# A change to a kernel

A Trainium2 kernel in raw Bass for eight cores. Each change is traced through the code before it is run; then its result is given, and at the end why.

## The inputs

From the reference program:

~~~python
D_MODEL = 1024
BATCH = 4
SEQ = 8192
DEPTH = 1
CHUNK = 64
MIX_WIDTH = D_MODEL
CONV_WIDTH = MIX_WIDTH // 2
CONV_GROUPS = 8
CONV_K = 3
GMLP_WIDTH = MIX_WIDTH - CONV_WIDTH
GMLP_HEADS = 8
GMLP_HEAD_DIM = GMLP_WIDTH // GMLP_HEADS
GMLP_BLOCK = 128
D_FF = 4 * D_MODEL
IN_PROJ = 3 * CONV_WIDTH + 2 * GMLP_WIDTH
EPS = 1e-6
kernel_name = "hybrid_conv_gmlp_parallel_block"
def setup_inputs(seed: int = 0) -> dict:
    key = jax.random.key(seed)
    ks = jax.random.split(key, 16)
    f32 = jnp.float32
    nrm = lambda k, shape, scale: (jax.random.normal(k, shape, f32) * scale)
    return {
        "x": jax.random.normal(ks[0], (BATCH, SEQ, D_MODEL), f32),
        "norm1_g": 1.0 + nrm(ks[1], (DEPTH, D_MODEL), 0.02),
        "w_in": nrm(ks[2], (DEPTH, D_MODEL, IN_PROJ), D_MODEL ** -0.5),
        "conv_w": nrm(ks[3], (DEPTH, CONV_WIDTH, CONV_K), CONV_K ** -0.5),
        "gmlp_ln_g": 1.0 + nrm(ks[4], (DEPTH, GMLP_WIDTH), 0.02),
        "gmlp_ln_b": nrm(ks[5], (DEPTH, GMLP_WIDTH), 0.02),
        "gmlp_ws": nrm(ks[6], (DEPTH, GMLP_HEADS, GMLP_BLOCK, GMLP_BLOCK), GMLP_BLOCK ** -0.5),
        "gmlp_bs": 1.0 + nrm(ks[7], (DEPTH, GMLP_HEADS, GMLP_BLOCK), 0.02),
        "out_norm_conv_g": 1.0 + nrm(ks[8], (DEPTH, CONV_WIDTH), 0.02),
        "out_norm_gmlp_g": 1.0 + nrm(ks[9], (DEPTH, GMLP_WIDTH), 0.02),
        "w_out": nrm(ks[10], (DEPTH, MIX_WIDTH, D_MODEL), MIX_WIDTH ** -0.5),
        "norm2_g": 1.0 + nrm(ks[11], (DEPTH, D_MODEL), 0.02),
        "w_up": nrm(ks[12], (DEPTH, D_MODEL, D_FF), D_MODEL ** -0.5),
        "w_down": nrm(ks[13], (DEPTH, D_FF, D_MODEL), D_FF ** -0.5),
        "final_g": 1.0 + nrm(ks[14], (D_MODEL,), 0.02),
    }
~~~

## The kernel

This version passes the check below. Parts that the changes do not touch are left out, as marked.

~~~python
import contextlib
import numpy as np
import concourse.bass as bass
import concourse.mybir as mybir
from concourse.bass_utils import run_bass_kernel_spmd
F32 = mybir.dt.float32
BF16 = mybir.dt.bfloat16
ALU = mybir.AluOpType
AF = mybir.ActivationFunctionType
NCORES = 8
D = 1024
SEQ = 8192
BATCH = 4
TOK = SEQ * BATCH // NCORES
MT = 512
NMT = TOK // MT
NGRP = NMT // 2
EPS = 1e-6
NPRM = 52
HW = 32
ENGS = ("pe", "act", "dve", "pool", "sp")
class Op:
    __slots__ = ("eng", "fn", "dma_key", "deps", "needs_inc", "sem", "semval", "waits", "idx", "dur", "seq",
                 "slack", "nbytes", "preds", "succs", "npred", "ready_t", "start", "finish", "bl", "prio")
    def __init__(self, eng, fn, dma_key, idx, dur):
        self.eng = eng
# ... lines 27 to 29 left out
        self.dur = dur
# ... lines 31 to 35 left out
class Sched:
# ... lines 37 to 41 left out
    def add(self, eng, fn, reads=(), writes=(), dma_key=None, dur=None, n=512, nbytes=0, prio=1, seq=False,
            slack=0.0):
# ... lines 44 to 54 left out
        op.seq = seq
        op.slack = slack
        op.nbytes = nbytes
# ... lines 58 to 165 left out
    def resolve(self):
        for op in self.ops:
# ... lines 168 to 174 left out
            op.waits = list(need.values())
# ... lines 176 to 184 left out
    def assign(self, eng_sems, dma_sems):
        cnt = {e: 0 for e in ENGS}
        dcnt = {}
        for op in self.ops:
# ... lines 189 to 192 left out
            elif op.needs_inc:
                cnt[op.eng] += 1
                op.sem = eng_sems[op.eng]
                op.semval = cnt[op.eng]
        self.final_dma = dict(dcnt)
    def emit(self, eng, e):
        waited = {}
        for op in self.by_eng[eng]:
            best = {}
            for d in op.waits:
                key = id(d.sem)
                if d.semval > best.get(key, (None, 0))[1]:
                    best[key] = (d.sem, d.semval)
            for key, (sem, val) in best.items():
                if waited.get(key, 0) >= val:
                    continue
                e.wait_ge(sem, val)
                waited[key] = val
# ... lines 211 to 215 left out
def build_program():
    nc = bass.Bass("TRN2", target_bir_lowering=False)
    S = Sched()
    xT = nc.dram_tensor("xT", [NMT, 128, 8 * MT], F32, kind="ExternalInput").ap()
    xh = nc.dram_tensor("xh", [128, 8, HW], F32, kind="ExternalInput").ap()
    prm_d = nc.dram_tensor("prm", [128, NPRM], F32, kind="ExternalInput").ap()
    bsf_d = nc.dram_tensor("bsf", [128, 4, 128], F32, kind="ExternalInput").ap()
    wst_d = nc.dram_tensor("wst", [128, 8, 128], F32, kind="ExternalInput").ap()
    w_in = nc.dram_tensor("w_in", [D, 2560], F32, kind="ExternalInput").ap()
# ... lines 225 to 227 left out
    oT = nc.dram_tensor("oT", [NMT, 128, 8 * MT], F32, kind="ExternalOutput").ap()
    def cut(w):
        return w.rearrange("(k p) n -> p k n", p=128)
    pieces = [(cut(w_in[:, 2048:2560]), 512), (cut(w_in[:, 0:1024]), 1024), (cut(w_in[:, 1024:2048]), 1024),
# ... lines 232 to 234 left out
        pieces.append((cut(w_down[1024 * p:1024 * (p + 1), :]), 1024))
    NPIECE = len(pieces)
    es = contextlib.ExitStack()
    with es:
        def sb(name, shape, dt):
            return es.enter_context(nc.sbuf_tensor(name, shape, dt))
        X = [sb(f"X{i}", [128, 8, MT], F32) for i in range(3)]
# ... lines 242 to 283 stand in the diff
            return v
        def alloc_bank():
            return nxt("bank", 7)
        SBANK = 7
        def pe_group(bank, mms, reads, seq=True, slack=0.0, gate=()):
            def fn(e, mms=mms):
                ins = None
                for (o, l, r, st, sp) in mms:
                    ins = e.matmul(o, lhsT=l, rhs=r, start=st, stop=sp)
                return ins
            dur = sum(0.0025 + max(r.shape[-1], 96) / 2400.0 for (_o, _l, r, _a, _b) in mms)
            banks = bank if isinstance(bank, list) else [bank]
            S.add("pe", fn, reads=reads, writes=[("ps", b) for b in banks] + list(gate), dur=dur, seq=seq, slack=slack)
        def wk(slot, qs=(0, 1, 2, 3)):
            return [("W", slot)] + [("Wq", slot, q) for q in qs]
        def cast_part(i, q, dst, src, nb):
            S.add("pool", lambda e: e.dma_start(out=dst, in_=src), writes=[("Wq", i % 4, q)],
                  dma_key=("cast", i, q), nbytes=nb, seq=True)
        def cast_quarter(i, q):
            src, n = pieces[i]
            cast_part(i, q, RING[i % 4][:, :, 256 * q:256 * (q + 1)], src[:, :, 256 * q:256 * (q + 1)], 4 * 128 * 2048)
        def load_piece(i):
            src, n = pieces[i]
            slot = i % 4
            S.add("pool", lambda e: e.dma_start(out=RING[slot][:, :, 0:n], in_=src), writes=wk(slot),
                  dma_key=("cast", i), nbytes=4 * 128 * 8 * n, seq=True)
        def load_x(m, reads=()):
            xb = m % 3
            for j in range(4):
                src = xT[m, :, 2 * MT * j:2 * MT * (j + 1)].rearrange("p (k t) -> p k t", k=2)
                S.add("sp", lambda e, src=src, j=j: e.dma_start(out=X[xb][:, 2 * j:2 * j + 2, :], in_=src),
                      reads=list(reads), writes=[("X", xb, 2 * j), ("X", xb, 2 * j + 1)], dma_key=("xl", xb, j),
                      nbytes=4 * 128 * 2 * MT)
        def store_x(m, j, lo=0, hi=MT, tag=None):
            xb = m % 3
            dst = oT[m].rearrange("p (k t) -> p k t", k=8)[:, 2 * j:2 * j + 2, lo:hi]
            keys = [("X", xb, 2 * j), ("X", xb, 2 * j + 1)] if tag is None else [("Xh", 2 * j, tag), ("Xh", 2 * j + 1, tag)]
            S.add("sp", lambda e: e.dma_start(out=dst, in_=X[xb][:, 2 * j:2 * j + 2, lo:hi]),
                  reads=keys, writes=[("out", m, j, tag)],
                  dma_key=("xs", xb if tag is None else 3 + tag, j), nbytes=4 * 128 * 2 * (hi - lo))
        def rstd_from_ms(out_ap, in_ap, reads, wkey, n):
            S.add("act", lambda e: e.activation(out=out_ap, in_=in_ap, func=AF.Ln, bias=EPST[:, :], scale=1.0),
# ... lines 326 to 334 stand in the diff
                else:
                    qi = nxt("sqf", 2)
                    sq, skey = SQF[qi], ("SQF", qi)
                S.add("act", lambda e, c=c, sq=sq: e.activation(out=sq[:, :], in_=src[:, c, :], func=AF.Square),
# ... lines 339 to 365 stand in the diff
            pe_group(SBANK, [(PS[SBANK][:, 0:HW], ONESD[:, :], SQH[:, k, :], k == 0, k == 7) for k in range(8)],
                     reads=[("VH", 0), ("const",)], seq=False, slack=1.0)
            rstd_from_ms(RSH, PS[SBANK][:, 0:HW], [("ps", SBANK)], ("YB", 1), HW)
            for k in range(8):
                S.add("dve", lambda e, k=k: e.scalar_tensor_tensor(
                    out=HH[:, k, :], in0=XH[:, k, :], scalar=pcol(G1, k), in1=RSH,
                    op0=ALU.mult, op1=ALU.mult),
                    reads=[("YB", 0), ("YB", 1), ("const",)], writes=[("VH", 1)], n=HW)
        def halo_z(hc):
            WBC, WXU = RING[1], RING[2]
            mms = []
# ... lines 377 to 382 left out
                    mms.append((PS[SBANK][:, 2 * HW * c2 + HW:2 * HW * (c2 + 1)],
                                WXU[:, k, c * 128:(c + 1) * 128], HH[:, k, :], k == 0, k == 7))
            pe_group(SBANK, mms, reads=[("VH", 1)] + wk(1, (2 + hc,)) + wk(2, (hc,)))
            psv = PS[SBANK][:, 0:4 * HW].rearrange("p (c j) -> p c j", c=2)
            S.add("act", lambda e: e.activation(out=CH[:, 2 * hc:2 * hc + 2, :], in_=psv[:, :, 0:HW], func=AF.Identity),
                  reads=[("ps", SBANK)], writes=[("CH", hc), ("YB", 2)], n=64)
            S.add("dve", lambda e: e.tensor_tensor(
# ... lines 390 to 400 stand in the diff
                for k in range(8):
                    pe_group(banks, [(PS[banks[t]][:, :], HT[:, hm, k, t * 128:(t + 1) * 128], WV[:, k, 0:512],
                                      k == 0, k == 7) for t in range(4)],
                             reads=[("HT", hm, k), ("Wq", 0, k // 4)])
            for u in range(2):
                for t in (2 * u, 2 * u + 1):
                    bank = banks[t]
                    if m > 0:
# ... lines 409 to 421 stand in the diff
                S.add("dve", lambda e, ts=ts: e.tensor_scalar(out=LNM[:, ts, 0], in0=LNS[:, 0, ts],
                                                              scalar1=1.0 / 512.0, scalar2=None, op0=ALU.mult),
                      reads=skeys, writes=[mkey], n=2)
                S.add("dve", lambda e, ts=ts: e.tensor_tensor(out=LNS[:, 2, ts], in0=LNM[:, ts, 0],
                                                              in1=LNM[:, ts, 0], op=ALU.mult),
                      reads=[mkey], writes=[("LNS", 2, u)], n=2)
                S.add("dve", lambda e, ts=ts: e.scalar_tensor_tensor(
# ... lines 429 to 444 stand in the diff
                               "B": (RING[1], 0, 1, c // 2)}[which]
            bank = alloc_bank()
            pe_group(bank, [(PS[bank][:, :], W[:, k, off + c * 128:off + (c + 1) * 128], HT[:, hm, k, :],
                             k == 0, k == 7) for k in range(8)],
# ... lines 449 to 500 stand in the diff
                for t in range(4):
# ... lines 502 to 531 stand in the diff
                out=X[xb][:, dc, :], in0=PS[bank][:, :], in1=X[xb][:, dc, :], op=ALU.add),
                reads=[("ps", bank), ("X", xb, dc)], writes=[("X", xb, dc)])
        def out_proj(m):
            xb, mm_ = m % 3, m % 2
            WO = RING[3]
            for dc in range(8):
                bank = alloc_bank()
# ... lines 539 to 542 left out
        def ffn_up(m, p, gate=()):
            hm = m % 2
            slot = (4 + 2 * p) % 4
            WU = RING[slot]
            for fc in range(8):
                bank = alloc_bank()
# ... lines 549 to 576 stand in the diff
            xb, hm = m % 3, m % 2
            slot_w = (5 + 2 * p) % 4
            WD = RING[slot_w]
            HM = MT // 2
# ... lines 581 to 591 stand in the diff
                    S.add("act", lambda e, dc=dc, lo=lo, hi=hi: e.activation(
                        out=VS[:, dc, :], in_=X[xb][:, dc, lo:hi], func=AF.Square),
                        reads=[("Xh", dc, hf)], writes=[("VS", dc)], n=HM)
# ... lines 595 to 601 stand in the diff
                        out=X[xb][:, k, lo:hi], in0=X[xb][:, k, lo:hi], scalar=pcol(GF, k), in1=RS[rs][:, 0:HM],
                        op0=ALU.mult, op1=ALU.mult),
                        reads=[("Xh", k, hf), ("RS", rs), ("const",)], writes=[("Xh", k, hf)], n=HM + 40)
                for j in range(4):
                    store_x(m, j, lo, hi, hf)
# ... lines 607 to 687 stand in the diff
                    continue
                ffn_up(mB, p)
                idx = 8 + 2 * p
                if idx < NPIECE:
                    load_piece(idx)
# ... lines 693 to 699 stand in the diff
                    load_x(mB + 2)
                ffn_down(mB, p)
                idx = 9 + 2 * p
                if idx < NPIECE:
# ... lines 704 to 711 stand in the diff
        dma_sems = {k: es.enter_context(nc.semaphore("dma_" + "_".join(str(x) for x in k))) for k in dma_keys}
        S.assign(eng_sems, dma_sems)
        block = es.enter_context(nc.Block())
        @block.tensor
        def _(e):
            S.emit("pe", e)
        @block.scalar
        def _(e):
            S.emit("act", e)
        @block.vector
        def _(e):
            S.emit("dve", e)
        @block.gpsimd
        def _(e):
            S.emit("pool", e)
        @block.sync
        def _(e):
# ... lines 729 to 749 left out
    bs = f(inp["gmlp_bs"][0])
# ... lines 751 to 766 left out
        xh = np.zeros((HW, D), np.float32)
# ... lines 768 to 786 left out
~~~

## The check

Each version is built for the chip and then run in the instruction-level simulator with its race detector on. The run must end, and the outputs must be finite and agree with the reference within bounds. A version can fail by a data race, a semaphore race, a deadlock, NaN or inf, wrong values, a read of memory that it has not written, or a refusal by the build. The simulator fills memory that was never written with NaN and refuses most reads of bytes that still belong to an earlier tile. The race detector takes semaphore waits and drains, with what follows from them, as order. Queue order serves between TensorE's matmuls and transposes, except in the row-tile case below; on another engine it does not order a compute instruction's write after an earlier compute instruction's read, whatever the distance. It also counts as data races, when nothing orders them, two engines on one PSUM bank and 32-partition quadrant, reads included; two matmuls from different row tiles of one tiling mode into one bank and quadrant; and two Pool instructions in which different Q7 cores both read or both write the same 16 partitions, the cores being counted from each operand's start partition. A wait on an engine's compute instruction covers its earlier compute instructions. Most reads of SBUF or PSUM bytes last written under another tensor's name are refused, padding included.

## Change 1, to the kernel above

~~~diff
--- before.py
+++ after.py
@@ -242,42 +242,44 @@
         HT = sb("HT", [128, 2, 8, MT], BF16)
         SQF = [sb(f"SQF{i}", [128, MT], F32) for i in range(2)]
         SACC = [sb(f"SACC{i}", [128, MT], F32) for i in range(2)]
-        SSUM = sb("SSUM", [128, MT], BF16)
-        RS = [sb(f"RS{i}", [128, MT], F32) for i in range(3)]
-        Z = sb("Z", [128, 4, MT + 2], F32)
-        CT = [sb(f"CT{i}", [128, MT], F32) for i in range(2)]
+        SSUM = [sb(f"SSUM{i}", [128, MT], BF16) for i in range(2)]
+        RS = [sb(f"RS{i}", [128, MT], F32) for i in range(2)]
+        RSF = [sb(f"RSF{i}", [128, MT], F32) for i in range(2)]
+        R2 = [sb(f"R2{i}", [128, MT], F32) for i in range(2)]
+        MS = [sb(f"MS{i}", [128, MT], F32) for i in range(2)]
+        Z = [sb(f"Z{i}", [128, MT + 2], F32) for i in range(2)]
+        ZT = sb("ZT", [128, 4, 2], F32)
         YA = sb("YA", [128, 4, MT], F32)
-        T2 = [sb(f"T2{i}", [128, MT], F32) for i in range(2)]
         YB = sb("YB", [128, 4, MT], F32)
         VH = sb("VH", [128, 4, MT], BF16)
         ATY = sb("ATY", [128, 16 * MT], BF16)
-        RL = [sb(f"RL{i}", [128, MT], F32) for i in range(3)]
+        RL = [sb(f"RL{i}", [128, MT], F32) for i in range(4)]
         RING = [sb(f"RING{i}", [128, 8, 1024], BF16) for i in range(4)]
         PRM = sb("PRM", [128, NPRM], F32)
         BIAS = sb("BIAS", [128, 4, 128], F32)
         WST = sb("WST", [128, 8, 128], BF16)
         ONESD = sb("ONESD", [128, 128], BF16)
         ONESE = sb("ONESE", [128, 128], BF16)
+        ONE1 = sb("ONE1", [128, 64], BF16)
         EPST = sb("EPST", [128, 1], F32)
+        LNE = sb("LNE", [128, 2, 4], F32)
         LNS = sb("LNS", [128, 3, 4], F32)
         LNM = sb("LNM", [128, 4, 2], F32)
         LNR = sb("LNR", [128, 4], F32)
         LNB = sb("LNB", [128, 4], F32)
         PS = [es.enter_context(nc.psum_tensor(f"PS{i}", [128, MT], F32)) for i in range(8)]
-        BSF = YA[:, 0, :].rearrange("p (c i) -> p c i", c=4)
         XH = YB[:, 0, 0:8 * HW].rearrange("p (k j) -> p k j", k=8)
         RSH = YB[:, 1, 0:HW]
         CH = YB[:, 2, 0:4 * HW].rearrange("p (c j) -> p c j", c=4)
         ZH = YB[:, 3, 0:4 * HW].rearrange("p (c j) -> p c j", c=4)
         SQH = VH[:, 0, 0:8 * HW].rearrange("p (k j) -> p k j", k=8)
         HH = VH[:, 1, 0:8 * HW].rearrange("p (k j) -> p k j", k=8)
-        ONE1 = VH[:, 2, 0:64]
         AT = ATY[:].rearrange("p (f t) -> p f t", f=8)
         YN = ATY[:].rearrange("p (m e t) -> p m e t", m=2, e=8)
         G1, G2, GF, GCONV, GGM, GLN, BLN, CW = 0, 8, 16, 24, 28, 32, 36, 40
         def pcol(base, k):
             return PRM[:, base + k:base + k + 1]
-        state = {"bank": 0, "sacc": 0, "sqf": 0, "rs": 0, "ct": 0, "t2": 0, "rl": 0}
+        state = {"bank": 0, "sacc": 0, "sqf": 0, "rs": 0, "rl": 0, "ss": 0, "z": 0}
         def nxt(name, n):
             v = state[name]
             state[name] = (v + 1) % n
@@ -326,9 +328,10 @@
                   reads=reads + [("const",)], writes=[wkey], n=n + 90)
             S.add("act", lambda e: e.activation(out=out_ap, in_=out_ap, func=AF.Exp, scale=-0.5),
                   reads=[wkey], writes=[wkey], n=n)
-        def rms_stats(src, src_keys, n, ones, gate=()):
+        def sum_squares(src, src_keys, n, ones, gate=()):
             ai = nxt("sacc", 2)
-            acc, akey, tkey = SACC[ai], ("SACC", ai), ("SSUM",)
+            si = nxt("ss", 2)
+            acc, akey, tkey = SACC[ai], ("SACC", ai), ("SSUM", si)
             for c in range(n):
                 if c == 0:
                     sq, skey = acc, akey
@@ -339,27 +342,58 @@
                       reads=[src_keys[c]] + list(gate), writes=[skey])
                 if c == 0:
                     continue
-                dst, dkey = (SSUM, tkey) if c == n - 1 else (acc, akey)
+                dst, dkey = (SSUM[si], tkey) if c == n - 1 else (acc, akey)
                 S.add("dve", lambda e, sq=sq, dst=dst: e.tensor_tensor(
                     out=dst[:, :], in0=acc[:, :], in1=sq[:, :], op=ALU.add),
                     reads=[akey, skey], writes=[dkey])
-            pe_group(SBANK, [(PS[SBANK][:, :], ones[:, :], SSUM[:, :], True, True)],
+            pe_group(SBANK, [(PS[SBANK][:, :], ones[:, :], SSUM[si][:, :], True, True)],
                      reads=[tkey, ("const",)], seq=False, slack=0.4)
-            slot = nxt("rs", 3)
-            rstd_from_ms(RS[slot][:, :], PS[SBANK][:, :], [("ps", SBANK)], ("RS", slot), MT)
-            return slot
-        def normalize(out_fn, src_fn, gbase, n, slot, in_keys, out_keys):
+            return si
+        def normalize(out_fn, src_fn, gbase, n, rs, rskey, in_keys, out_keys):
             for k in range(n):
                 S.add("dve", lambda e, k=k: e.scalar_tensor_tensor(
-                    out=out_fn(k), in0=src_fn(k), scalar=pcol(gbase, k), in1=RS[slot][:, :],
+                    out=out_fn(k), in0=src_fn(k), scalar=pcol(gbase, k), in1=rs[:, :],
                     op0=ALU.mult, op1=ALU.mult),
-                    reads=[in_keys[k], ("RS", slot), ("const",)], writes=[out_keys[k]], n=MT + 40)
-        def x_norm(m, gbase, gate=()):
+                    reads=[in_keys[k], rskey, ("const",)], writes=[out_keys[k]], n=MT + 40)
+        def gain_cast(m, gbase, k, eng, gate=()):
+            xb, hm = m % 3, m % 2
+            if eng == "act":
+                S.add("act", lambda e: e.activation(out=HT[:, hm, k, :], in_=X[xb][:, k, :], func=AF.Identity,
+                                                    scale=pcol(gbase, k)),
+                      reads=[("X", xb, k), ("const",)] + list(gate), writes=[("HT", hm, k)], n=MT + 110)
+            else:
+                S.add("dve", lambda e: e.tensor_scalar(out=HT[:, hm, k, :], in0=X[xb][:, k, :],
+                                                       scalar1=pcol(gbase, k), scalar2=None, op0=ALU.mult),
+                      reads=[("X", xb, k), ("const",)] + list(gate), writes=[("HT", hm, k)], dur=0.45)
+        def norm1(m, engs="aaaaaaaa", gate=()):
             xb, hm = m % 3, m % 2
             xk = [("X", xb, k) for k in range(8)]
-            slot = rms_stats(X[xb], xk, 8, ONESD, gate)
-            normalize(lambda k: HT[:, hm, k, :], lambda k: X[xb][:, k, :], gbase, 8, slot, xk,
-                      [("HT", hm, k) for k in range(8)])
+            for k in range(8):
+                gain_cast(m, G1, k, "act" if engs[k] == "a" else "dve", gate)
+            si = sum_squares(X[xb], xk, 8, ONESD, gate)
+            rs = nxt("rs", 2)
+            S.add("act", lambda e: e.activation(out=RS[rs][:, :], in_=PS[SBANK][:, :], func=AF.Ln, bias=EPST[:, :],
+                                                scale=1.0),
+                  reads=[("ps", SBANK), ("const",)], writes=[("RS", rs)], n=MT + 90)
+            S.add("act", lambda e: e.activation(out=MS[hm][:, :], in_=PS[SBANK][:, :], func=AF.Identity,
+                                                bias=EPST[:, :], scale=1.0),
+                  reads=[("ps", SBANK), ("const",)], writes=[("MS", hm)], n=MT + 90)
+            S.add("act", lambda e: e.activation(out=R2[hm][:, :], in_=RS[rs][:, :], func=AF.Exp, scale=-1.0),
+                  reads=[("RS", rs)], writes=[("R2", hm)])
+            pe_group(SBANK, [(PS[SBANK][:, HW * t:HW * (t + 1)], SSUM[si][:, 128 * t:128 * (t + 1)],
+                              ONESD[:, 0:HW], True, True) for t in range(4)],
+                     reads=[("SSUM", si), ("const",)], seq=False, slack=0.4)
+            psv = PS[SBANK][:, 0:4 * HW].rearrange("p (t j) -> p t j", t=4)
+            S.add("dve", lambda e: e.tensor_scalar(out=LNE[:, hm, :], in0=psv[:, :, 0], scalar1=EPS,
+                                                   scalar2=EPS * EPS, op0=ALU.mult, op1=ALU.add),
+                  reads=[("ps", SBANK)], writes=[("LNE", hm)], n=4)
+        def norm2(m):
+            xb, hm = m % 3, m % 2
+            xk = [("X", xb, k) for k in range(8)]
+            for k in range(8):
+                gain_cast(m, G2, k, "act")
+            sum_squares(X[xb], xk, 8, ONESD)
+            rstd_from_ms(RSF[hm][:, :], PS[SBANK][:, :], [("ps", SBANK)], ("RSF", hm), MT)
         def halo_norm():
             S.add("act", lambda e: e.activation(out=SQH, in_=XH, func=AF.Square),
                   reads=[("YB", 0)], writes=[("VH", 0)], n=256)
@@ -390,11 +424,16 @@
                 out=ZH[:, 2 * hc:2 * hc + 2, :], in0=psv[:, :, HW:2 * HW], in1=CH[:, 2 * hc:2 * hc + 2, :],
                 op=ALU.mult),
                 reads=[("ps", SBANK), ("CH", hc), ("YB", 2)], writes=[("ZH", hc), ("YB", 3)], n=64)
-            S.add("dve", lambda e: e.tensor_copy(out=Z[:, 2 * hc:2 * hc + 2, 0:2],
+            S.add("dve", lambda e: e.tensor_copy(out=ZT[:, 2 * hc:2 * hc + 2, :],
                                                  in_=ZH[:, 2 * hc:2 * hc + 2, HW - 2:HW]),
-                  reads=[("ZH", hc), ("YB", 3)], writes=[("Z", 2 * hc), ("Z", 2 * hc + 1)], n=4)
+                  reads=[("ZH", hc), ("YB", 3)], writes=[("ZT", 2 * hc), ("ZT", 2 * hc + 1)], n=4)
+        def vhat(m):
+            if m % 2 == 0:
+                return VH, [("VH", t) for t in range(4)]
+            return YN[:, 1, 4:8, :], [("ATY", 12 + t) for t in range(4)]
         def stage1_v(m):
             hm = m % 2
+            vh, vk = vhat(m)
             WV = RING[0]
             banks = [alloc_bank() for _t in range(4)]
             if m == 0:
@@ -409,13 +448,12 @@
                         pe_group(bank, [(PS[bank][:, :], HT[:, hm, k, t * 128:(t + 1) * 128], WV[:, k, 0:512],
                                          k == 0, k == 7) for k in range(8)],
                                  reads=[("HT", hm, k) for k in range(8)] + wk(0))
-                    r1, r2 = nxt("rl", 3), nxt("rl", 3)
-                    S.add("act", lambda e, t=t, bank=bank, r1=r1: e.activation(
-                        out=RL[r1][:, :], in_=PS[bank][:, :], func=AF.Identity, accum_out=LNS[:, 0, t:t + 1]),
-                        reads=[("ps", bank)], writes=[("RL", r1), ("LNS", 0, t)], dur=0.7)
-                    S.add("act", lambda e, t=t, bank=bank, r2=r2: e.activation(
-                        out=RL[r2][:, :], in_=PS[bank][:, :], func=AF.Square, accum_out=LNS[:, 1, t:t + 1]),
-                        reads=[("ps", bank)], writes=[("RL", r2), ("LNS", 1, t)], dur=0.7)
+                    S.add("act", lambda e, t=t, bank=bank: e.activation(
+                        out=vh[:, t, :], in_=PS[bank][:, :], func=AF.Identity, accum_out=LNS[:, 0, t:t + 1]),
+                        reads=[("ps", bank)], writes=[vk[t], ("LNS", 0, t)], dur=0.78)
+                    S.add("act", lambda e, t=t, bank=bank: e.activation(
+                        out=vh[:, t, :], in_=PS[bank][:, :], func=AF.Square, accum_out=LNS[:, 1, t:t + 1]),
+                        reads=[("ps", bank)], writes=[vk[t], ("LNS", 1, t)], dur=0.78)
                 ts = slice(2 * u, 2 * u + 2)
                 skeys = [("LNS", a, t) for a in range(2) for t in (2 * u, 2 * u + 1)]
                 mkey = ("LNM", u)
@@ -429,16 +467,26 @@
                     out=LNM[:, ts, 1], in0=LNS[:, 1, ts], scalar=1.0 / 512.0, in1=LNS[:, 2, ts],
                     op0=ALU.mult, op1=ALU.subtract),
                     reads=skeys + [("LNS", 2, u)], writes=[mkey], n=2)
-                rstd_from_ms(LNR[:, ts], LNM[:, ts, 1], [mkey], ("LNR", u), 2)
+                S.add("dve", lambda e, ts=ts: e.tensor_tensor(out=LNM[:, ts, 1], in0=LNM[:, ts, 1],
+                                                              in1=LNE[:, hm, ts], op=ALU.add),
+                      reads=[mkey, ("LNE", hm)], writes=[mkey], n=2)
+                S.add("act", lambda e, ts=ts: e.activation(out=LNR[:, ts], in_=LNM[:, ts, 1], func=AF.Ln),
+                      reads=[mkey], writes=[("LNR", u)], n=2)
+                S.add("act", lambda e, ts=ts: e.activation(out=LNR[:, ts], in_=LNR[:, ts], func=AF.Exp, scale=-0.5),
+                      reads=[("LNR", u)], writes=[("LNR", u)], n=2)
                 S.add("dve", lambda e, ts=ts: e.scalar_tensor_tensor(
                     out=LNB[:, ts], in0=LNM[:, ts, 0], scalar=-1.0, in1=LNR[:, ts], op0=ALU.mult, op1=ALU.mult),
                     reads=[("LNR", u), mkey], writes=[("LNB", u)], n=2)
                 for t in (2 * u, 2 * u + 1):
                     bank = banks[t]
                     S.add("act", lambda e, t=t, bank=bank: e.activation(
-                        out=VH[:, t, :], in_=PS[bank][:, :], func=AF.Identity,
+                        out=vh[:, t, :], in_=PS[bank][:, :], func=AF.Identity,
                         bias=LNB[:, t:t + 1], scale=LNR[:, t:t + 1]),
-                        reads=[("ps", bank), ("LNR", u), ("LNB", u)], writes=[("VH", t)], n=MT + 190)
+                        reads=[("ps", bank), ("LNR", u), ("LNB", u)], writes=[vk[t]], n=MT + 190)
+        def ybuf(m, which):
+            first = (m == 0) or (m > 1 and which == "a")
+            Y, key = (YA, "YA") if first else (YB, "YB")
+            return Y, [(key, c) for c in range(4)]
         def conv_mms(m, c, which):
             hm = m % 2
             W, off, slot, q = {"C": (RING[1], 512, 1, 2 + c // 2), "X": (RING[2], 0, 2, c // 2),
@@ -449,52 +497,61 @@
                      reads=[("HT", hm, k) for k in range(8)] + wk(slot, (q,)))
             return bank
         def conv_c(c, bC):
-            ci = nxt("ct", 2)
-            S.add("act", lambda e: e.activation(out=CT[ci][:, :], in_=PS[bC][:, :], func=AF.Identity),
-                  reads=[("ps", bC)], writes=[("CT", ci)])
+            ci = nxt("rl", 4)
+            S.add("act", lambda e: e.activation(out=RL[ci][:, :], in_=PS[bC][:, :], func=AF.Identity),
+                  reads=[("ps", bC)], writes=[("RL", ci)])
             return ci
-        def conv_z(c, ci, bX):
+        def conv_z(m, c, ci, bX):
+            hm = m % 2
+            Y, yk = ybuf(m, "a")
+            zi = nxt("z", 2)
+            S.add("dve", lambda e: e.tensor_tensor(out=RL[ci][:, :], in0=RL[ci][:, :], in1=R2[hm][:, :], op=ALU.mult),
+                  reads=[("RL", ci), ("R2", hm)], writes=[("RL", ci)])
+            S.add("dve", lambda e: e.tensor_copy(out=Z[zi][:, 0:2], in_=ZT[:, c, :]),
+                  reads=[("ZT", c)], writes=[("Z", zi, 0)], n=2)
             S.add("dve", lambda e: e.tensor_tensor(
-                out=Z[:, c, 2:2 + MT], in0=PS[bX][:, :], in1=CT[ci][:, :], op=ALU.mult),
-                reads=[("ps", bX), ("CT", ci)], writes=[("Z", c)])
-            S.add("act", lambda e: e.activation(out=YA[:, c, :], in_=Z[:, c, 2:2 + MT], func=AF.Identity,
+                out=Z[zi][:, 2:2 + MT], in0=PS[bX][:, :], in1=RL[ci][:, :], op=ALU.mult),
+                reads=[("ps", bX), ("RL", ci)], writes=[("Z", zi, 1)])
+            S.add("dve", lambda e: e.tensor_copy(out=ZT[:, c, :], in_=Z[zi][:, MT:MT + 2]),
+                  reads=[("Z", zi, 1)], writes=[("ZT", c)], n=2)
+            S.add("act", lambda e: e.activation(out=Y[:, c, :], in_=Z[zi][:, 2:2 + MT], func=AF.Identity,
                                                 scale=pcol(CW, 3 * c + 2)),
-                  reads=[("Z", c), ("const",)], writes=[("YA", c)], n=MT + 110)
+                  reads=[("Z", zi, 1), ("const",)], writes=[yk[c]], n=MT + 110)
             for tap in (1, 0):
                 S.add("dve", lambda e, tap=tap: e.scalar_tensor_tensor(
-                    out=YA[:, c, :], in0=Z[:, c, tap:tap + MT], scalar=pcol(CW, 3 * c + tap), in1=YA[:, c, :],
+                    out=Y[:, c, :], in0=Z[zi][:, tap:tap + MT], scalar=pcol(CW, 3 * c + tap), in1=Y[:, c, :],
                     op0=ALU.mult, op1=ALU.add),
-                    reads=[("Z", c), ("YA", c), ("const",)], writes=[("YA", c)], n=MT + 40)
-        def conv_b(c, bB):
+                    reads=[("Z", zi, 0), ("Z", zi, 1), yk[c], ("const",)], writes=[yk[c]], n=MT + 40)
+        def conv_b(m, c, bB):
+            Y, yk = ybuf(m, "a")
             S.add("dve", lambda e: e.tensor_tensor(
-                out=YA[:, c, :], in0=PS[bB][:, :], in1=YA[:, c, :], op=ALU.mult),
-                reads=[("ps", bB), ("YA", c)], writes=[("YA", c)])
-            S.add("dve", lambda e: e.tensor_copy(out=Z[:, c, 0:2], in_=Z[:, c, MT:MT + 2]),
-                  reads=[("Z", c)], writes=[("Z", c)], n=2)
-        def stage1_conv(m):
+                out=Y[:, c, :], in0=PS[bB][:, :], in1=Y[:, c, :], op=ALU.mult),
+                reads=[("ps", bB), yk[c]], writes=[yk[c]])
+        def conv(m, cs, halo=None):
+            if m > 1:
+                for c in cs:
+                    bC = conv_mms(m, c, "C")
+                    ci = conv_c(c, bC)
+                    bX = conv_mms(m, c, "X")
+                    conv_z(m, c, ci, bX)
+                    bB = conv_mms(m, c, "B")
+                    conv_b(m, c, bB)
+                return
+            bX = [conv_mms(m, c, "X") for c in cs]
+            bC = [conv_mms(m, c, "C") for c in cs]
+            ci = [conv_c(c, b) for c, b in zip(cs, bC)]
             if m == 0:
-                for hc in range(2):
-                    cs = (2 * hc, 2 * hc + 1)
-                    bX = [conv_mms(m, c, "X") for c in cs]
-                    bC = [conv_mms(m, c, "C") for c in cs]
-                    ci = [conv_c(c, b) for c, b in zip(cs, bC)]
-                    halo_z(hc)
-                    for c, i_, b in zip(cs, ci, bX):
-                        conv_z(c, i_, b)
-                    bB = [conv_mms(m, c, "B") for c in cs]
-                    for c, b in zip(cs, bB):
-                        conv_b(c, b)
-                return
-            for c in range(4):
-                bC = conv_mms(m, c, "C")
-                ci = conv_c(c, bC)
-                bX = conv_mms(m, c, "X")
-                conv_z(c, ci, bX)
-                bB = conv_mms(m, c, "B")
-                conv_b(c, bB)
+                halo_z(cs[0] // 2)
+            for c, i_, b in zip(cs, ci, bX):
+                conv_z(m, c, i_, b)
+            bB = [conv_mms(m, c, "B") for c in cs]
+            for c, b in zip(cs, bB):
+                conv_b(m, c, b)
         def stage1_su(m):
             hm = m % 2
             WXU = RING[2]
+            vh, vk = vhat(m)
+            Y, yk = ybuf(m, "b")
             for c in range(4):
                 bS, bU = alloc_bank(), alloc_bank()
                 mms = []
@@ -502,30 +559,35 @@
                     for hh in range(2):
                         h = 2 * c + hh
                         mms.append((PS[bS][64 * hh:64 * hh + 64, t * 128:(t + 1) * 128],
-                                    VH[:, t, h * 64:(h + 1) * 64], WST[:, h, :], True, True))
-                pe_group(bS, mms, reads=[("VH", t) for t in range(4)] + [("WST",)])
+                                    vh[:, t, h * 64:(h + 1) * 64], WST[:, h, :], True, True))
+                pe_group(bS, mms, reads=vk + [("WST",)])
                 pe_group(bU, [(PS[bU][:, :], WXU[:, k, 512 + c * 128:512 + (c + 1) * 128], HT[:, hm, k, :],
                                k == 0, k == 7) for k in range(8)],
                          reads=[("HT", hm, k) for k in range(8)] + wk(2, (2 + c // 2,)))
-                ti = nxt("t2", 2)
+                ti = nxt("rl", 4)
                 bias_b = BIAS[:, c, :].unsqueeze(1).broadcast_to([128, 4, 128])
                 S.add("dve", lambda e, c=c, ti=ti, bS=bS, bias_b=bias_b: e.scalar_tensor_tensor(
-                    out=T2[ti][:, :].rearrange("p (t i) -> p t i", t=4),
+                    out=RL[ti][:, :].rearrange("p (t i) -> p t i", t=4),
                     in0=PS[bS][:, :].rearrange("p (t i) -> p t i", t=4),
                     scalar=pcol(GLN, c), in1=bias_b, op0=ALU.mult, op1=ALU.add),
-                    reads=[("ps", bS), ("BIAS",), ("const",)], writes=[("T2", ti)], n=MT + 40)
+                    reads=[("ps", bS), ("BIAS",), ("const",)], writes=[("RL", ti)], n=MT + 40)
                 S.add("dve", lambda e, c=c, ti=ti, bU=bU: e.tensor_tensor(
-                    out=YB[:, c, :], in0=PS[bU][:, :], in1=T2[ti][:, :], op=ALU.mult),
-                    reads=[("ps", bU), ("T2", ti)], writes=[("YB", c)])
+                    out=Y[:, c, :], in0=PS[bU][:, :], in1=RL[ti][:, :], op=ALU.mult),
+                    reads=[("ps", bU), ("RL", ti)], writes=[yk[c]])
         def y_norm(m, which):
             mm_ = m % 2
-            if which == "a":
-                src, key, gbase, ebase = YA, "YA", GCONV, 0
-            else:
-                src, key, gbase, ebase = YB, "YB", GGM, 4
-            yk = [(key, c) for c in range(4)]
-            slot = rms_stats(src, yk, 4, ONESE)
-            normalize(lambda c: YN[:, mm_, ebase + c, :], lambda c: src[:, c, :], gbase, 4, slot, yk,
+            gbase, ebase = (GCONV, 0) if which == "a" else (GGM, 4)
+            src, yk = ybuf(m, which)
+            sum_squares(src, yk, 4, ONESE)
+            rs = nxt("rs", 2)
+            S.add("dve", lambda e: e.scalar_tensor_tensor(
+                out=RS[rs][:, :], in0=MS[mm_][:, :], scalar=EPS, in1=PS[SBANK][:, :], op0=ALU.mult, op1=ALU.add),
+                reads=[("MS", mm_), ("ps", SBANK)], writes=[("RS", rs)], n=MT + 40)
+            S.add("act", lambda e: e.activation(out=RS[rs][:, :], in_=RS[rs][:, :], func=AF.Ln),
+                  reads=[("RS", rs)], writes=[("RS", rs)])
+            S.add("act", lambda e: e.activation(out=RS[rs][:, :], in_=RS[rs][:, :], func=AF.Exp, scale=-0.5),
+                  reads=[("RS", rs)], writes=[("RS", rs)])
+            normalize(lambda c: YN[:, mm_, ebase + c, :], lambda c: src[:, c, :], gbase, 4, RS[rs], ("RS", rs), yk,
                       [("ATY", mm_ * 8 + ebase + c) for c in range(4)])
         def add_to_x(xb, dc, bank):
             S.add("dve", lambda e: e.tensor_tensor(
@@ -549,28 +611,40 @@
                 pe_group(bank, [(PS[bank][:, :], WU[:, k, fc * 128:(fc + 1) * 128], HT[:, hm, k, :],
                                  k == 0, k == 7) for k in range(8)],
                          reads=[("HT", hm, k) for k in range(8)] + wk(slot), gate=gate if fc == 0 else ())
-                ri = nxt("rl", 3)
-                S.add("act", lambda e, ri=ri, bank=bank: e.activation(out=RL[ri][:, :], in_=PS[bank][:, :],
-                                                                      func=AF.Relu),
-                      reads=[("ps", bank)], writes=[("RL", ri)])
+                ri = nxt("rl", 4)
+                S.add("dve", lambda e, ri=ri, bank=bank: e.scalar_tensor_tensor(
+                    out=RL[ri][:, :], in0=PS[bank][:, :], scalar=0.0, in1=RSF[hm][:, :], op0=ALU.max, op1=ALU.mult),
+                    reads=[("ps", bank), ("RSF", hm)], writes=[("RL", ri)], n=MT + 40)
                 S.add("act", lambda e, ri=ri, fc=fc: e.activation(
                     out=AT[:, fc, hm * MT:(hm + 1) * MT], in_=RL[ri][:, :], func=AF.Square),
                     reads=[("RL", ri)], writes=[("ATY", fc * 2 + hm)])
-        def ffn_down(m, p):
+        def ffn_down(m, p, close=False):
             xb, hm = m % 3, m % 2
             slot = (5 + 2 * p) % 4
             WD = RING[slot]
-            for dc in range(8):
+            if close:
+                bs = [alloc_bank() for _ in range(2)]
+                for (f0, f1) in ((0, 6), (6, 8)):
+                    for dc in range(2):
+                        pe_group(bs[dc], [(PS[bs[dc]][:, :], WD[:, fc, dc * 128:(dc + 1) * 128],
+                                           AT[:, fc, hm * MT:(hm + 1) * MT], fc == 0, fc == 7)
+                                          for fc in range(f0, f1)],
+                                 reads=[("ATY", fc * 2 + hm) for fc in range(f0, f1)] + wk(slot))
+                for dc in range(2):
+                    add_to_x(xb, dc, bs[dc])
+            for dc in range(2 if close else 0, 8):
                 bank = alloc_bank()
                 pe_group(bank, [(PS[bank][:, :], WD[:, fc, dc * 128:(dc + 1) * 128],
                                  AT[:, fc, hm * MT:(hm + 1) * MT], fc == 0, fc == 7) for fc in range(8)],
                          reads=[("ATY", fc * 2 + hm) for fc in range(8)] + wk(slot))
                 add_to_x(xb, dc, bank)
-        def final(m):
+        def final(m, gate=()):
             xb = m % 3
             xk = [("X", xb, k) for k in range(8)]
-            slot = rms_stats(X[xb], xk, 8, ONESD)
-            normalize(lambda k: X[xb][:, k, :], lambda k: X[xb][:, k, :], GF, 8, slot, xk, xk)
+            sum_squares(X[xb], xk, 8, ONESD, gate)
+            rs = nxt("rs", 2)
+            rstd_from_ms(RS[rs][:, :], PS[SBANK][:, :], [("ps", SBANK)], ("RS", rs), MT)
+            normalize(lambda k: X[xb][:, k, :], lambda k: X[xb][:, k, :], GF, 8, RS[rs], ("RS", rs), xk, xk)
             for j in range(4):
                 store_x(m, j)
         def tail_down_final(m, p):
@@ -581,11 +655,21 @@
             VS = VH[:].rearrange("p t (u j) -> p (t u) j", u=2)
             for hf in range(2):
                 lo, hi = hf * HM, (hf + 1) * HM
+                early = [alloc_bank() for _ in range(4)] if hf == 0 else []
+                for (f0, f1) in ((0, 6), (6, 8)):
+                    for dc, bank in enumerate(early):
+                        pe_group(bank, [(PS[bank][:, 0:HM], WD[:, fc, dc * 128:(dc + 1) * 128],
+                                         AT[:, fc, hm * MT + lo:hm * MT + hi], fc == 0, fc == 7)
+                                        for fc in range(f0, f1)],
+                                 reads=[("ATY", fc * 2 + hm) for fc in range(f0, f1)] + wk(slot_w))
                 for dc in range(8):
-                    bank = alloc_bank()
-                    pe_group(bank, [(PS[bank][:, 0:HM], WD[:, fc, dc * 128:(dc + 1) * 128],
-                                     AT[:, fc, hm * MT + lo:hm * MT + hi], fc == 0, fc == 7) for fc in range(8)],
-                             reads=[("ATY", fc * 2 + hm) for fc in range(8)] + wk(slot_w))
+                    if dc < len(early):
+                        bank = early[dc]
+                    else:
+                        bank = alloc_bank()
+                        pe_group(bank, [(PS[bank][:, 0:HM], WD[:, fc, dc * 128:(dc + 1) * 128],
+                                         AT[:, fc, hm * MT + lo:hm * MT + hi], fc == 0, fc == 7) for fc in range(8)],
+                                 reads=[("ATY", fc * 2 + hm) for fc in range(8)] + wk(slot_w))
                     S.add("dve", lambda e, dc=dc, bank=bank, lo=lo, hi=hi: e.tensor_tensor(
                         out=X[xb][:, dc, lo:hi], in0=PS[bank][:, 0:HM], in1=X[xb][:, dc, lo:hi], op=ALU.add),
                         reads=[("ps", bank), ("X", xb, dc)], writes=[("Xh", dc, hf)], n=HM)
@@ -595,7 +679,7 @@
                 for c in range(8):
                     pe_group(SBANK, [(PS[SBANK][:, 0:HM], ONESD[:, :], VS[:, c, :], c == 0, c == 7)],
                              reads=[("VS", c), ("const",)], seq=False, slack=0.4)
-                rs = nxt("rs", 3)
+                rs = nxt("rs", 2)
                 rstd_from_ms(RS[rs][:, 0:HM], PS[SBANK][:, 0:HM], [("ps", SBANK)], ("RS", rs), HM)
                 for k in range(8):
                     S.add("dve", lambda e, k=k, lo=lo, hi=hi, rs=rs: e.scalar_tensor_tensor(
@@ -607,81 +691,104 @@
         S.add("sp", lambda e: e.dma_start(out=PRM[:, :], in_=prm_d), writes=[("prm",)], dma_key=("misc", 0),
               nbytes=26624)
         load_x(0)
-        for kh in range(2):
-            cast_part(0, kh, RING[0][:, 4 * kh:4 * kh + 4, 0:512], pieces[0][0][:, 4 * kh:4 * kh + 4, :],
-                      4 * 128 * 2048)
-        for (i, q) in ((2, 0), (1, 2), (1, 0), (2, 1), (1, 3), (1, 1), (2, 2), (2, 3)):
+        for kh in range(4):
+            cast_part(0, kh, RING[0][:, 2 * kh:2 * kh + 2, 0:512], pieces[0][0][:, 2 * kh:2 * kh + 2, :],
+                      4 * 128 * 1024)
+        for (i, q) in ((2, 0), (1, 2), (1, 0)):
             cast_quarter(i, q)
+        WSF = [RSF[i][:, :].rearrange("p (h i) -> p h i", h=4) for i in range(2)]
+        S.add("sp", lambda e: e.dma_start(out=XH, in_=xh), reads=[("Wq", 0, 1)], writes=[("YB", 0)], dma_key=("misc", 4),
+              nbytes=131072)
+        load_x(1, reads=[("Wq", 0, 3)])
+        for (i, q) in ((2, 1), (1, 3), (1, 1), (2, 2), (2, 3)):
+            cast_quarter(i, q)
+        late = [("Wq", 1, 0)]
+        S.add("sp", lambda e: e.dma_start(out=WSF[0], in_=wst_d[:, 0:4, :]), reads=late, writes=[("RSF", 0)],
+              dma_key=("misc", 2), nbytes=262144)
+        S.add("sp", lambda e: e.dma_start(out=WSF[1], in_=wst_d[:, 4:8, :]), reads=late, writes=[("RSF", 1)],
+              dma_key=("misc", 3), nbytes=262144)
+        S.add("sp", lambda e: e.dma_start(out=BIAS[:, :, :], in_=bsf_d), reads=late, writes=[("BIAS",)], dma_key=("misc", 1),
+              nbytes=262144)
         load_piece(3)
-        WSF = [RL[0][:, :].rearrange("p (h i) -> p h i", h=4), RL[1][:, :].rearrange("p (h i) -> p h i", h=4)]
-        late = [("Wq", 0, 0)]
-        S.add("sp", lambda e: e.dma_start(out=XH, in_=xh), reads=late, writes=[("YB", 0)], dma_key=("misc", 4),
-              nbytes=131072)
-        S.add("sp", lambda e: e.dma_start(out=WSF[0], in_=wst_d[:, 0:4, :]), reads=late, writes=[("RL", 0)],
-              dma_key=("misc", 2), nbytes=262144)
-        S.add("sp", lambda e: e.dma_start(out=WSF[1], in_=wst_d[:, 4:8, :]), reads=late, writes=[("RL", 1)],
-              dma_key=("misc", 3), nbytes=262144)
-        S.add("sp", lambda e: e.dma_start(out=BSF, in_=bsf_d), reads=late, writes=[("YA", 0)], dma_key=("misc", 1),
-              nbytes=262144)
-        load_x(1, reads=[("Wq", 1, 2)])
         def consts(e):
             e.memset(ONESD[:, :], 1.0 / D)
             e.memset(ONESE[:, :], 1.0 / 512.0)
-            e.memset(ONE1, 1.0)
+            e.memset(ONE1[:, :], 1.0)
             return e.memset(EPST[:, :], EPS)
-        S.add("dve", consts, writes=[("const0",), ("VH", 2)], n=300)
+        S.add("dve", consts, writes=[("const0",), ("ONE1",)], n=300)
         S.add("act", lambda e: e.activation(out=LNB[:, 0:1], in_=EPST[:, :], func=AF.Ln),
               reads=[("const0",)], writes=[("LNB", 0)], n=1)
         S.add("dve", lambda e: e.tensor_copy(out=PRM[:, 0:1], in_=PRM[:, 0:1]),
               reads=[("const0",), ("prm",)], writes=[("const",)], n=1)
-        x_norm(0, G1)
-        S.add("dve", lambda e: e.tensor_copy(out=WST[:, 0:4, :], in_=WSF[0]),
-              reads=[("RL", 0)], writes=[("WST",)])
-        S.add("dve", lambda e: e.tensor_copy(out=WST[:, 4:8, :], in_=WSF[1]),
-              reads=[("RL", 1)], writes=[("WST",)])
-        S.add("dve", lambda e: e.memset(WST[64:128, :, 0:64], 0.0), reads=[("WST",)], writes=[("WST",)])
-        mms = []
-        for c in range(4):
-            for hh in range(2):
-                mms.append((PS[SBANK][64 * hh:64 * hh + 64, c * 128:(c + 1) * 128], ONE1,
-                            WST[:, 2 * c + hh, :], True, True))
-        halo_norm()
-        pe_group(SBANK, mms, reads=[("WST",), ("VH", 2)], seq=False, slack=1.0)
-        S.add("dve", lambda e: e.tensor_tensor(out=BIAS[:, :, :],
-                                               in0=PS[SBANK][:, :].rearrange("p (c i) -> p c i", c=4),
-                                               in1=PRM[:, BLN:BLN + 4].unsqueeze(2).broadcast_to([128, 4, 128]),
-                                               op=ALU.mult),
-              reads=[("ps", SBANK), ("const",)], writes=[("BIAS",)])
-        S.add("dve", lambda e: e.tensor_tensor(out=BIAS[:, :, :], in0=BIAS[:, :, :], in1=BSF, op=ALU.add),
-              reads=[("BIAS",), ("YA", 0)], writes=[("BIAS",)])
+        def spatial_consts():
+            S.add("dve", lambda e: e.tensor_copy(out=WST[:, 0:4, :], in_=WSF[0]),
+                  reads=[("RSF", 0)], writes=[("WST",)])
+            S.add("dve", lambda e: e.tensor_copy(out=WST[:, 4:8, :], in_=WSF[1]),
+                  reads=[("RSF", 1)], writes=[("WST",)])
+            S.add("dve", lambda e: e.memset(WST[64:128, :, 0:64], 0.0), reads=[("WST",)], writes=[("WST",)])
+            mms = []
+            for c in range(4):
+                for hh in range(2):
+                    mms.append((PS[SBANK][64 * hh:64 * hh + 64, c * 128:(c + 1) * 128], ONE1[:, :],
+                                WST[:, 2 * c + hh, :], True, True))
+            pe_group(SBANK, mms, reads=[("WST",), ("ONE1",)], seq=False, slack=1.0)
+            for c in range(4):
+                S.add("dve", lambda e, c=c: e.scalar_tensor_tensor(
+                    out=BIAS[:, c, :], in0=PS[SBANK][:, 128 * c:128 * (c + 1)], scalar=pcol(BLN, c),
+                    in1=BIAS[:, c, :], op0=ALU.mult, op1=ALU.add),
+                    reads=[("ps", SBANK), ("const",), ("BIAS",)], writes=[("BIAS",)], n=128)
         for g in range(NGRP):
             mA, mB = 2 * g, 2 * g + 1
             last = g == NGRP - 1
-            stage1_v(mA)
-            x_norm(mB, G1)
-            stage1_conv(mA)
-            y_norm(mA, "a")
-            stage1_su(mA)
-            y_norm(mA, "b")
-            stage1_v(mB)
-            load_piece(4)
-            stage1_conv(mB)
-            load_piece(5)
-            y_norm(mB, "a")
-            stage1_su(mB)
-            load_piece(6)
-            y_norm(mB, "b")
+            if g == 0:
+                norm1(mA, "dadadada")
+                halo_norm()
+                stage1_v(mA)
+                conv(mA, (0, 1))
+                norm1(mB)
+                stage1_v(mB)
+                load_piece(4)
+                conv(mB, (0, 1))
+                spatial_consts()
+                conv(mA, (2, 3))
+                y_norm(mA, "a")
+                conv(mB, (2, 3))
+                load_piece(5)
+                y_norm(mB, "a")
+                stage1_su(mA)
+                y_norm(mA, "b")
+                stage1_su(mB)
+                load_piece(6)
+                y_norm(mB, "b")
+            else:
+                stage1_v(mA)
+                norm1(mB)
+                conv(mA, (0, 1, 2, 3))
+                y_norm(mA, "a")
+                stage1_su(mA)
+                y_norm(mA, "b")
+                stage1_v(mB)
+                load_piece(4)
+                conv(mB, (0, 1, 2, 3))
+                load_piece(5)
+                y_norm(mB, "a")
+                stage1_su(mB)
+                load_piece(6)
+                y_norm(mB, "b")
             out_proj(mA)
-            x_norm(mA, G2)
+            norm2(mA)
             out_proj(mB)
             load_piece(7)
-            x_norm(mB, G2)
+            norm2(mB)
             for p in range(4):
                 ffn_up(mA, p, gate=[("gate", g, p)])
-                if p == 0 and not last:
-                    load_x(mA + 2, reads=[("gate", g, 0)])
+                if p == 0:
+                    if g > 0:
+                        final(mA - 1, gate=[("gate", g, 0)])
+                    if not last:
+                        load_x(mA + 2, reads=[("gate", g, 0)])
                 if last and p == 3:
-                    ffn_down(mA, p)
+                    ffn_down(mA, p, close=True)
                     final(mA)
                     ffn_up(mB, p)
                     tail_down_final(mB, p)
@@ -693,7 +800,7 @@
                 elif not last:
                     load_piece(idx - NPIECE)
                 if p == 3:
-                    x_norm(mA + 2, G1, gate=[("gate", g, 3)])
+                    norm1(mA + 2, gate=[("gate", g, 3)])
                 ffn_down(mA, p)
                 if p == 3:
                     final(mA)
@@ -704,8 +811,6 @@
                     load_piece(idx)
                 elif not last:
                     load_piece(idx - NPIECE)
-            if not last:
-                final(mB)
         S.schedule()
         dma_keys = S.resolve()
         eng_sems = {e_: es.enter_context(nc.semaphore(f"sem_{e_}")) for e_ in ENGS}
~~~

### Trace

1. The diff in order, with no judgement yet.
   - Buffers: SSUM becomes two, RS goes from three to two, RL from three to four. RSF, R2, MS, ZT, LNE and a separate ONE1 are added, Z shrinks, and CT and T2 go. BSF is dropped.
   - Norms: `sum_squares`, `gain_cast`, `norm1` and `norm2` replace `rms_stats` and `x_norm`. They use SBANK (PS[7]), HT, RS, RSF, R2, MS and LNE.
   - `halo_z` writes ZT. `stage1_v` writes `vhat(m)`: VH for even m, ATY units 12 to 15 for odd m.
   - `ybuf` picks YA or YB. The conv and spatial helpers move to RL slots, and they and the FFN helper scale late.
   - `ffn_down` and the tail split some accumulations 0..5 and 6..7.
   - Start-up: piece 0 is cast in four parts. The small loads move behind other casts.
   - Group loop: group 0 is reordered, and `final(mB)` moves into the next group.

2. Space, in bytes per partition. X 49152, HT 16384, SQF 4096, SACC 4096, SSUM 2048, RS, RSF, R2 and MS 16384 together, Z 4112, ZT 32, YA and YB 16384, VH 4096, ATY 16384, RL 8192, RING 65536. PRM 208, BIAS 2048, WST 2048, ONESD and ONESE 512, ONE1 128, EPST 4, LNE 32, LNS 48, LNM 32, LNR and LNB 32. The total is 211988. The Trainium skill's SBUF page puts usable space at about 208 KiB, which is 212992. The sum fits by about 1 KiB.

3. Does the scaling algebra hold? With r the per-token rstd, `R2` is Exp(-Ln(ms+eps)) = r². The product of raw C and raw X times R2 is then the true z. The missing r on B leaves y short by r, and `y_norm` uses `MS*EPS + PS`, which is mean(y²) + eps/r², so the ratio is unchanged. LNE is EPS·ms + EPS² = eps/r², added to the raw variance. In the FFN, max(ps,0)·RSF followed by Square gives relu². The values agree.

4. The LNE matmuls: four outputs `PS[SBANK][:, HW*t:HW*(t+1)]`, each with start and stop, in one bank. The PSUM page says a first matmul clears bits and not data, so columns 0, 32, 64 and 96 keep their results. The DVE read takes column 0 of each 32-wide block, declared through ("ps", 7). This is sound.

5. Aliases in group 0. CH and ZH lie in YB[2] and YB[3]. conv(mB,(0,1)) writes YB[0] and YB[1] after `halo_norm` has read XH and RSH. `halo_z(1)` comes before conv(mB,(2,3)) touches YB[2] and YB[3]. For m=0, y_norm "a" reads YA before `stage1_su` rewrites it. HH lies in VH[1], and `stage1_v(0)` writes VH[1] before `halo_z` reads it. The old order had the same overwrite, so it affects two boundary tokens per core in either version and does not separate them.

6. Deferred final: at g=1, `final(1)` uses X[1], then load_x(4) refills X[1] under the same keys. At g=3 (last), final(5) runs and final(6) follows `close=True`. Tile 7 is finished by the tail. The X slots agree.

7. Split accumulation: in the tail, four early banks a..a+3 get fc 0..5 and then 6..7, start at fc 0 and stop at fc 7. dc 4..7 take a+4, a+5, a+6 and a again, and bank a's add was added at dc 0. The bank keys order this.

8. Start-up casts. The new loop is
   `for kh in range(4): cast_part(0, kh, RING[0][:, 2 * kh:2 * kh + 2, 0:512], ...)`.
   `cast_part` declares `writes=[("Wq", i % 4, q)]` with `dma_key=("cast", i, q)`. Hence:
   - kh 0 writes k 0,1 under ("Wq",0,0);
   - kh 1 writes k 2,3 under ("Wq",0,1);
   - kh 2 writes k 4,5 under ("Wq",0,2);
   - kh 3 writes k 6,7 under ("Wq",0,3).
   Each has its own DMA semaphore.

9. The consumer is the m == 0 branch of `stage1_v`, which lies between two hunks and is unchanged:
   `reads=[("HT", hm, k), ("Wq", 0, k // 4)]`, with rhs `WV[:, k, 0:512]` and WV = RING[0].
   - k=0,1: key 0, bytes from kh 0. Correct.
   - k=2,3: key 0, bytes from kh 1. The wrong part is named.
   - k=4,5: key 1, bytes from kh 2. Wrong.
   - k=6,7: key 1, bytes from kh 3. Wrong.
   Before the change there were two parts of four k each, and k // 4 matched them. Now no read in this loop names ("Wq",0,2) or ("Wq",0,3).

10. Does another path order these reads? The HT reads come from `gain_cast` of X[0], loaded by `load_x(0)`, which has no reads. `halo_norm` hangs on XH, whose load reads ("Wq",0,1) only. That may cover kh 1 on some schedules, not kh 2 or 3. `load_x(1, reads=[("Wq", 0, 3)])` feeds norm1(1), added after `stage1_v(0)`, and nothing in `stage1_v(0)` reads its results. ("Wq",0,2) has no waiter at all until `wk(0)` in stage1_v(1), which is later in program order.

11. Does the Pool queue order the parts? All four casts are issued by gpsimd in sequence. The DMA page states that DMAs on one queue are not ordered in completion and that only the full completion count shows that data has landed. A wait on part 1's semaphore therefore says nothing of parts 2 and 3. The left-out lines of `add` and `resolve` work from the declared keys, and the keys declare no such edge.

12. The rest of start-up: WSF sits in RSF, loaded under ("RSF",i), read in `spatial_consts` and rewritten later by `norm2`. BIAS is loaded and then updated in place under ("BIAS",). ONE1 and ZT are written before use. These close.

13. Forecast. Steps 2 to 7 and 12 close, apart from the shared overwrite in step 5. Step 9 leaves PE reads of RING[0][:, 4:8, 0:512] unordered against two DMA writes, on the first tile of every core. If the parts had not landed, the symptom could instead be a read of unwritten NaN. The missing order exists on any timing, so a race detector that takes only waits and drains, with what follows from them, as order here is expected to report the data race first.

Verdict before the run: it fails with a data race (chance of passing: 4 in 100).

### Result

The version failed with a data race.

~~~text
RaceCondition: Single-core race (core 0)
READ(RING0) without proper synchronization with prior op WRITE(RING0) that updates dma_cast_0_1 to 16, but this READ only waited on dma_cast_0_1 >= 0. The prior op is SDMA packets on SWDGE queue 0 (qPoolDynamic) engines 0,1,2,3,4,5,6,7,8,9,10,11,12,13,14,15 (#1 on engine 0).
Prior Instruction I-12420 :  PL DMACopy out=[dt.bfloat16@RING0_set+2048:[[8192, 128], [1024, 2], [1, 512]]] in=[dt.float32@w_in_set+657408:[[2560, 128], [327680, 2], [1, 512]]] queue=qPoolDynamic mode=Copy oob_is_err=True cce_op=AluOpType.bypass single_packet=False ant_dge_precooked=False  update:S[dma_cast_0_1]+=16
Current Instruction I-58 :  PE Matmult out=[dt.float32@PS0_set:[[512, 128], [1, 512]]] in=[dt.bfloat16@RING0_set+2048:[[8192, 128], [1, 512]], dt.bfloat16@HT_set+1024:[[8192, 128], [1, 128]]] start_tensor_calc=False stop_tensor_calc=False tile_size=(128, 128) tile_position=(0, 0) 
~~~

## Trying a fix

Step 9 found it. RING0 offset 2048 is k=2, written by the copy that updates dma_cast_0_1; matmul I-58 waited on dma_cast_0_1 >= 0 only. The repair must name the part holding each k, which is k // 2 with four two-k parts.

~~~diff
--- before.py
+++ after.py
@@ -441,5 +441,5 @@
                     pe_group(banks, [(PS[banks[t]][:, :], HT[:, hm, k, t * 128:(t + 1) * 128], WV[:, k, 0:512],
                                       k == 0, k == 7) for t in range(4)],
-                             reads=[("HT", hm, k), ("Wq", 0, k // 4)])
+                             reads=[("HT", hm, k), ("Wq", 0, k // 2)])
             for u in range(2):
                 for t in (2 * u, 2 * u + 1):
~~~

With k // 2, k 0 to 7 name parts 0,0,1,1,2,2,3,3, exactly the bytes each cast writes, so every first-tile matmul waits for its own part. No buffer or semaphore is added, and the casts wait on nothing from this loop, so no cycle arises. The other readers of piece 0 use wk(0), all four parts. The remaining risk is a fault later in the reordered group 0 or the deferred final, hidden by this early stop; the printed keys there look complete. Chance of passing: 84 in 100.

The patched version passed the check.

The patched version passed the simulator check; it was not run on a chip. The patch cures the fault: each read names the part that holds its bytes, with no order beyond that, and the four casts stay. "The printed keys there look complete" holds for order only: `HH` shares `("VH", 1)` with what `stage1_v(0)` writes before `halo_z` reads it. That place still needs mending. No other hunk is proven alone.

## Why change 1 failed

The deciding rule is in the Trainium skill's DMA page: DMAs on one queue are not ordered in completion, and only the full semaphore count shows that the data has landed. The same `reads` line was right in the passing kernel, where two parts of four k each matched `k // 4`. A chip could multiply bytes that the cast has not yet replaced; no chip run shows it.

The trace in hindsight. The forecast was right. Steps 8 and 9 decided it, and step 11 closed the appeal to Pool queue order. Step 13 is true of what it names but incomplete: "unordered against two DMA writes" over `[:, 4:8, 0:512]` leaves out k 2 and 3. By step 9's own table the mismatched reads are k 2 to 7, from three parts. Step 10's doubt that the XH load "may cover kh 1" is settled: the reported read had no wait on that part. The byte total of 211988 recounts correctly.

Step 5 names a second fault, the overwrite of HH in VH[1] before `halo_z`. The repair leaves its printed lines untouched, so the patched version has it too. The check did not reject that version, which does not make the halo right. Step 11 leaned partly on the left-out lines of `add` and `resolve`.

To carry over. When a load is cut into more separately tracked DMAs, recompute the index by which every consumer names its part, including consumers outside the diff. Waiting on one part orders none of the parts issued after it, even on the same queue.
